# A change to a kernel

A Trainium2 kernel in Tile for eight cores. Each change is traced through the code before it is run; then its result is given, and at the end why.

## The inputs

From the reference program:

~~~python
D_MODEL = 1024
BATCH = 1
SEQ = 1024
DEPTH = 2
A_HEADS = 8
A_HEAD_DIM = 64
A_WIDTH = A_HEADS * A_HEAD_DIM
A_KV_RANK = 128
IDX_HEADS = 8
IDX_DIM = 64
TOPK_MAX = 256
Q_BLOCK = 128
POOL_WINDOWS = (2, 4, 8, 16)
POOL_WIDTH = D_MODEL - A_WIDTH
POOL_GROUP = POOL_WIDTH // len(POOL_WINDOWS)
EVEN_SPLITS = (A_WIDTH, A_WIDTH + A_KV_RANK, A_WIDTH + A_KV_RANK + IDX_HEADS * IDX_DIM, A_WIDTH + A_KV_RANK + IDX_HEADS * IDX_DIM + IDX_DIM, A_WIDTH + A_KV_RANK + IDX_HEADS * IDX_DIM + IDX_DIM + IDX_HEADS)
EVEN_IN = EVEN_SPLITS[-1] + POOL_WIDTH
C_HEADS = 8
C_HEAD_DIM = 128
C_WIDTH = C_HEADS * C_HEAD_DIM
CONV_WIDTH = 4
CHUNK = 64
ODD_SPLITS = (3 * C_WIDTH, 4 * C_WIDTH, 4 * C_WIDTH + C_HEADS)
ODD_IN = 4 * C_WIDTH + 2 * C_HEADS
D_FF = 4 * D_MODEL
N_EVEN = (DEPTH + 1) // 2
N_ODD = DEPTH // 2
ROPE_THETA = 10000.0
NORM_EPS = 1e-6
NEG_SCORE = -1e30
kernel_name = 'hybrid_dsa_pool_gdn_trunk'
~~~

The reference program's inputs, by name, type and shape, before any split over the cores:

~~~text
x: bfloat16 [1, 1024, 1024]
mix_norm: bfloat16 [2, 1024]
mlp_norm: bfloat16 [2, 1024]
w_ff1: bfloat16 [2, 1024, 4096]
w_ff2: bfloat16 [2, 4096, 1024]
ev_w_in: bfloat16 [1, 1024, 1736]
ev_kv_norm: bfloat16 [1, 128]
ev_w_uk: bfloat16 [1, 128, 64]
ev_w_uv: bfloat16 [1, 128, 64]
ev_pool_w: bfloat16 [1, 4, 128, 128]
ev_pool_scale: bfloat16 [1, 512]
ev_w_out: bfloat16 [1, 1024, 1024]
od_w_in: bfloat16 [1, 1024, 4112]
od_conv_w: bfloat16 [1, 4, 3072]
od_a_log: bfloat16 [1, 8]
od_dt_bias: bfloat16 [1, 8]
od_o_norm: bfloat16 [1, 128]
od_w_out: bfloat16 [1, 1024, 1024]
final_norm: bfloat16 [1024]
~~~

## The kernel

This version passes the check below. Parts that the changes do not touch are left out, as marked.

~~~python
from statistics import NormalDist
import numpy as np
import ml_dtypes
import concourse.bass as bass
from concourse import mybir
BF = mybir.dt.bfloat16
F = mybir.dt.float32
A = mybir.AluOpType
AF = mybir.ActivationFunctionType
X = mybir.AxisListType.X
ALL8 = [list(range(8))]
BIG = 1.0e30
# ... lines 13 to 19 left out
def _tables():
# ... lines 21 to 29 left out
    ta[:, 65] = np.where(pos < 256, -0.5 * BIG, 3.0e38)
# ... lines 31 to 54 left out
    steps = np.broadcast_to((4.0 * 0.5 ** np.arange(NITER + 1)).astype(np.float32)[None, :], (128, NITER + 1)).copy()
    b = ml_dtypes.bfloat16
    return ta, pt.reshape(8, 144, 512).astype(b), cb.reshape(128, 1536).astype(b), cf, steps
def kernel(tc, ins, outs):
    nc = tc.nc
    V, S, G, T, D = nc.vector, nc.scalar, nc.gpsimd, nc.tensor, nc.sync
# ... lines 61 to 67 left out
    def after(inst, dep):
        tc.add_manual_dep(inst.ins, dep.ins.name, mybir.DependencyInfo(mybir.DependencyClass.Sync, mybir.DependencyReason.DATA), reason="gate")
# ... lines 70 to 75 left out
    def gather(dst, src):
        with tc.collective(replica_groups=ALL8, shared_outs=[dst], sems=1) as cc:
            (recv,) = cc.sems
            cc.remote_dma_broadcast_einops(dst, src, remote_sem=recv, repeat="R p f -> S p R f")
            cc.wait_inc(recv, 16, acquire=[dst])
    order = tc.manual_schedule(engines={mybir.EngineType.Activation, mybir.EngineType.Pool})
    with order, tc.sbuf_pool(name="cst", bufs=1) as cst, tc.sbuf_pool(name="ring", bufs=1) as ring, tc.psum_pool(name="ps", bufs=1) as ps:
        def pA(name):
            return ps.tile([128, 1024], F, name=name, tag="A", bufs=2)
        def pB(name, dt=F):
            return ps.tile([128, 512], F, name=name, tag="B", bufs=4) if dt is F else ps.tile([128, 1024], BF, name=name, tag="B", bufs=4)
        gate = [None]
        def wchunk(name, dmas):
            t = ring.tile([128, 4096], BF, name=name, tag="w", bufs=RING)
            for o, i in dmas(t[:]):
                d = D.dma_start(out=o, in_=i)
                if gate[0] is not None:
                    after(d, gate[0])
                    gate[0] = None
# ... lines 95 to 107 left out
        def rpow(out, in_, p, scale=1.0):
            S.activation(out=out, in_=in_, func=AF.Ln, bias=epst[0:out.shape[0], :], scale=scale)
            S.activation(out=out, in_=out, func=AF.Exp, scale=p)
# ... lines 111 to 124 left out
        ident = cb[:, 0, :]
# ... lines 126 to 139 left out
        def evac_h(hp, co, l):
            if l == 0:
                V.tensor_copy(out=hT[:, co, :], in_=reg(hp, co))
            else:
                V.tensor_tensor(out=hT[:, co, :], in0=reg(hp, co), in1=hT[:, co, :], op=A.add)
            S.activation(out=hg[:, co, :], in_=hT[:, co, :], func=AF.Copy, scale=vecs[:, 16 + 8 * l + co:17 + 8 * l + co])
        def ff1(l, w1, pool, mid_step):
# ... lines 147 to 149 left out
            for c in range(8):
# ... lines 151 to 154 left out
                rl = pool.tile([128, 512], F, name="rl", bufs=2)
# ... lines 156 to 160 left out
        def mlp_t(l, w1, w2, pool, done):
            r2 = pool.tile([128, 128], F, name="r2")
            def scale(sq):
# ... lines 164 to 166 left out
                V.tensor_scalar(out=r2[:], in0=rp[:, 0:128], scalar1=1.0 / 1024, scalar2=1e-6, op0=A.mult, op1=A.add)
                V.reciprocal(out=r2[:], in_=r2[:])
            aT = ff1(l, w1, pool, scale)
            for co in range(8):
# ... lines 171 to 174 left out
                t = pool.tile([128, 128], F, name="mot", bufs=2)
                V.tensor_tensor(out=t[:], in0=mo[:, 0:128], in1=r2[:], op=A.mult)
                V.tensor_tensor(out=hT[:, co, :], in0=hT[:, co, :], in1=t[:], op=A.add)
                done(co)
        with tc.sbuf_pool(name="att", bufs=1) as at:
# ... lines 180 to 206 left out
            G.iota(cmask[:, 0:1024], pattern=[[1, 1024]], base=0, channel_multiplier=0, allow_small_or_imprecise_dtypes=True)
            G.tensor_scalar(out=cmask[:, 0:1024], in0=cmask[:, 0:1024], scalar1=tab[:, 64:65], scalar2=-BIG, op0=A.is_gt, op1=A.mult)
            warm = at.tile([128, 512], BF, name="warm", tag="pr", bufs=3)
            V.memset(warm[:], 0.0)
            wps = pB("wps")
            for j in range(7):
                T.matmul(wps[:], lhsT=warm[:, 0:128], rhs=warm[:], start=True, stop=True)
            tp = pB("tp0", BF)
            vp0 = pB("vp0", BF)
            T.transpose(vp0[:, 0:16], rows[0:16, :], ident[0:16, 0:16])
            V.tensor_copy(out=g0[:], in_=vp0[:, 0:16])
            for k in range(8):
                T.transpose(tp[:, k * 128:(k + 1) * 128], x0[:, k * 128:(k + 1) * 128], ident)
            for j in range(4):
                T.matmul(wps[:], lhsT=x0[:, 0:128], rhs=x0[:, 0:512], start=True, stop=True)
            tpv = blk(tp[:])
            xg = at.tile([128, 8, 128], F, name="xg", tag="f32s", bufs=3)
            hnT = at.tile([128, 2, 8, 128], BF, name="hnT")
            for hf in range(2):
                sl = slice(hf * 4, hf * 4 + 4)
                V.tensor_tensor(out=xg[:, sl, :], in0=tpv[:, sl, :], in1=bc(g0[:, sl], 128), op=A.mult)
                S.copy(out=hnT[:, 0, sl, :], in_=xg[:, sl, :])
            for hf in range(2):
                sl = slice(hf * 4, hf * 4 + 4)
                V.tensor_tensor(out=hnT[:, 1, sl, :], in0=xg[:, sl, :], in1=hnT[:, 0, sl, :], op=A.subtract)
            scr = at.tile([128, 1024], BF, name="scr", tag="pr", bufs=3)
            ss = at.tile([128, 1], F, name="ss")
            rstd = at.tile([128, 1], F, name="rstd")
            S.activation(out=scr[:], in_=x0[:], func=AF.Square, scale=1.0 / 32, accum_out=ss[:])
            rpow(rstd[:], ss[:], -0.5)
            pqi = pB("pqi")
            for k in range(8):
                T.matmul(pqi[:, 0:512], lhsT=hnT[:, 0, k, :], rhs=wQI[:, k * 512:(k + 1) * 512], start=(k == 0), stop=False)
            pkv = pB("pkv")
            for z in range(2):
                for k in range(8):
                    T.matmul(pkv[:, 0:200], lhsT=hnT[:, z, k, :], rhs=wA[:, k, :], start=(k == 0 and z == 0), stop=(k == 7 and z == 1))
            kvs = at.tile([128, 200], F, name="kvs")
            V.tensor_scalar(out=kvs[:], in0=pkv[:, 0:200], scalar1=rstd[:], scalar2=None, op0=A.mult)
            wi = kvs[:, 192:200]
            def rope(dst, src, nh, eng, tmp_tag):
                cos = mid(tab[:, 0:32], nh)
                sin = mid(tab[:, 32:64], nh)
                t1 = at.tile([128, nh, 32], F, name="rt1" + tmp_tag)
                t2 = at.tile([128, nh, 32], F, name="rt2" + tmp_tag)
                s4 = src.rearrange("p (h d) -> p h d", h=nh)
                a, b = s4[:, :, 0:32], s4[:, :, 32:64]
                eng.tensor_tensor(out=t1[:], in0=a, in1=cos, op=A.mult)
                eng.tensor_tensor(out=t2[:], in0=b, in1=sin, op=A.mult)
                eng.tensor_tensor(out=dst[:, :, 0:32], in0=t1[:], in1=t2[:], op=A.subtract)
                eng.tensor_tensor(out=t1[:], in0=a, in1=sin, op=A.mult)
                eng.tensor_tensor(out=t2[:], in0=b, in1=cos, op=A.mult)
                eng.tensor_tensor(out=dst[:, :, 32:64], in0=t1[:], in1=t2[:], op=A.add)
            ev1 = at.tile([128, 8, 128], BF, name="ev1")
            ev2 = at.tile([128, 8, 192], BF, name="ev2")
            gs1 = at.tile([128, 128], BF, name="gs1")
            gs2 = at.tile([128, 192], BF, name="gs2")
            def pack(src, dst, nm):
                kr = at.tile([128, 1, 64], F, name="kr" + nm)
                kd = at.tile([128, 2, 64], BF, name="kd" + nm)
                eng = V if nm == "i" else G
                rope(kr, src, 1, eng, "k" + nm)
                eng.tensor_copy(out=kd[:, 0, :], in_=kr[:, 0, :])
                eng.tensor_tensor(out=kd[:, 1, :], in0=kr[:, 0, :], in1=kd[:, 0, :], op=A.subtract)
                kp = pB("kp" + nm, BF)
                T.transpose(kp[:, 0:128], kd[:].rearrange("p a d -> p (a d)"), ident)
                V.tensor_copy(out=dst, in_=kp[:, 0:128])
            css = at.tile([128, 1], F, name="css")
            crs = at.tile([128, 1], F, name="crs")
            cscr = at.tile([128, 128], BF, name="cscr")
            S.activation(out=cscr[:], in_=kvs[:, 0:128], func=AF.Square, scale=float(128 ** -0.5), accum_out=css[:])
            rpow(crs[:], css[:], -0.5)
            cn = at.tile([128, 128], F, name="cn")
            S.activation(out=cn[:], in_=kvs[:, 0:128], func=AF.Copy, scale=crs[:])
            pack(kvs[:, 128:192], gs1[:], "i")
            gather(ev1[:], gs1[:])
            vps = pB("vps", BF)
            T.transpose(vps[:, 0:46], rows[0:46, :], ident[0:46, 0:46])
            V.tensor_copy(out=vecs[:, 0:46], in_=vps[:, 0:46])
            kvn = vecs[:, 36:37]
            ctp = pB("ctp")
            T.transpose(ctp[:, 0:128], cn[:], identF)
            cT = at.tile([128, 128], F, name="cT")
            cTh = at.tile([128, 2, 128], BF, name="cTh")
            S.activation(out=cT[:], in_=ctp[:, 0:128], func=AF.Copy, scale=kvn)
            S.copy(out=cTh[:, 0, :], in_=cT[:])
            V.tensor_tensor(out=cTh[:, 1, :], in0=cT[:], in1=cTh[:, 0, :], op=A.subtract)
            for k in range(8):
                T.matmul(pqi[:, 0:512], lhsT=hnT[:, 1, k, :], rhs=wQI[:, k * 512:(k + 1) * 512], start=False, stop=(k == 7))
                if k == 4:
                    kps = pB("kps")
                    for z in range(2):
# ... lines 299 to 305 stand in the diff
                hl = at.tile([128, 2, 8, 2, 64], BF, name="hl")
                S.copy(out=hl[:, 0, :, 0, :], in_=qr[:])
                eng.tensor_copy(out=hl[:, 0, :, 1, :], in_=hl[:, 0, :, 0, :])
                eng.tensor_tensor(out=hl[:, 1, :, 0, :], in0=qr[:], in1=hl[:, 0, :, 0, :], op=A.subtract)
                eng.tensor_copy(out=hl[:, 1, :, 1, :], in_=hl[:, 1, :, 0, :])
                return hl
            def heads_T(hl, name, eng):
                qT = at.tile([128, 2, 8, 128], BF, name=name + "T")
                for z in range(2):
                    qps = pB(name + "tp", BF)
                    for hh in range(8):
                        T.transpose(qps[:, hh * 128:(hh + 1) * 128], hl[:, z, hh, :, :].rearrange("p a d -> p (a d)"), ident)
                    if z == 0 or eng is not V:
                        S.copy(out=qT[:, z, :, :].rearrange("p h t -> p (h t)"), in_=qps[:])
# ... lines 320 to 337 stand in the diff
            D.dma_start(out=ph[:].rearrange("p g t -> p (g t)"), in_=pt_d[bass.ds(pid, 1), 128:144, :].rearrange("a p f -> (a p) f"))
            D.dma_start(out=pw[:], in_=ins["ev_pool_w"][0].rearrange("g c d -> c g d"))
            D.dma_start(out=cb[:, 1:12, :].rearrange("p a b -> p (a b)"), in_=cb_d[:, 128:1536])
            for c in range(3):
                D.dma_start(out=crow[4 * c:4 * c + 4, :], in_=ins["od_conv_w"][0, :, bass.ds(pid * 128 + c * 1024, 128)])
            wo = [wchunk("wo%d" % j, full(ins["ev_w_out"][0, j * 512:(j + 1) * 512, :])) for j in range(2)]
            odw = ins["od_w_in"][0].rearrange("(k p) c -> p k c", p=128)
            for c in (1, 2, 0):
                D.dma_start(out=wh[:, :, c, :], in_=odw[:, :, bass.ds(pid * 128 + c * 1024, 128)])
            for c in range(2):
                D.dma_start(out=wba[:, :, c:c + 1], in_=odw[:, :, bass.ds(pid + 4096 + 8 * c, 1)])
            D.dma_start(out=hs2[:, 0:1], in_=ins["od_a_log"][0:1, bass.ds(pid, 1)].broadcast_to([128, 1]))
# ... lines 350 to 355 stand in the diff
                    for z in range(2):
                        T.matmul(sp[n][:] if hh % 3 == 2 else sp[:, n * 512:(n + 1) * 512], lhsT=qiT[:, z, hh, :], rhs=ev1[:, 4 * n:4 * n + 4, :], start=(z == 0), stop=(z == 1))
                rel = at.tile([128, 1024], F, name="rel", tag="f32s", bufs=3)
                if hh % 3 == 2:
                    for n in range(2):
# ... lines 361 to 369 stand in the diff
                    else:
                        V.scalar_tensor_tensor(out=acc[:, h_], in0=rel[:, h_], scalar=wi[:, hh:hh + 1], in1=acc[:, h_], op0=A.mult, op1=A.add)
            s2 = at.tile([128, 1], F, name="s2")
            sqj = at.tile([128, 256], BF, name="sqj")
            S.activation(out=sqj[:], in_=acc[:, 0:256], func=AF.Square, scale=1.0 / 16, accum_out=s2[:])
            s1 = at.tile([128, 1], F, name="s1")
            sig = at.tile([128, 1], F, name="sig")
            V.tensor_reduce(out=s1[:], in_=acc[:, 0:256], axis=X, op=A.add)
            V.tensor_scalar(out=s1[:], in0=s1[:], scalar1=1.0 / 256, scalar2=None, op0=A.mult)
            V.scalar_tensor_tensor(out=sig[:], in0=s1[:], scalar=s1[:], in1=s2[:], op0=A.mult, op1=A.subtract)
# ... lines 380 to 385 stand in the diff
                lp = pA("lp")
                for n in range(2):
                    for z in range(2):
                        T.matmul(lp[:, n * 512:(n + 1) * 512], lhsT=qT[:, z, hh, :], rhs=ev2[:, 4 * n:4 * n + 4, 0:128], start=(z == 0), stop=(z == 1))
                S.copy(out=slog[:, hh, :], in_=lp[:])
            yT = at.tile([128, 8, 128], BF, name="yT")
            xtp = pB("xtp", BF)
            for k in range(8):
                T.transpose(xtp[:, k * 16:(k + 1) * 16], xh[:, k * 128:(k + 1) * 128], ident[0:16, 0:16])
            cvp = pB("cvp", BF)
            T.transpose(cvp[:, 0:12], crow[:], ident[0:12, 0:12])
            S.copy(out=cvw[:], in_=cvp[:, 0:12])
            xhT = at.tile([128, 8, 16], BF, name="xhT")
            for k in range(8):
                S.activation(out=xhT[:, k, :], in_=xtp[:, k * 16:(k + 1) * 16], func=AF.Copy, scale=g0[:, k:k + 1])
            scrh = at.tile([16, 1024], BF, name="scrh", tag="pr", bufs=3)
            ssh = at.tile([16, 1], F, name="ssh")
            S.activation(out=scrh[:], in_=xh[:], func=AF.Square, scale=1.0 / 32, accum_out=ssh[:])
            rpow(ssh[:], ssh[:], -0.5)
            pu = pB("pu")
            puh = pB("puh")
            for k in range(8):
                T.matmul(pu[:], lhsT=hnT[:, 0, k, :], rhs=wU[:, k * 512:(k + 1) * 512], start=(k == 0), stop=(k == 7))
            for k in range(8):
                T.matmul(puh[0:16, :], lhsT=xhT[:, k, :], rhs=wU[:, k * 512:(k + 1) * 512], start=(k == 0), stop=(k == 7))
            us = at.tile([128, 512], BF, name="us")
            uh = at.tile([16, 512], BF, name="uh")
            S.activation(out=us[:], in_=pu[:], func=AF.Copy, scale=rstd[:])
            S.activation(out=uh[:], in_=puh[0:16, :], func=AF.Copy, scale=ssh[:])
            pps = pB("pps")
            for g in range(4):
                s_ = slice(g * 128, (g + 1) * 128)
                T.matmul(pps[:, s_], lhsT=us[:, s_], rhs=pt[:, g, :], start=True, stop=False)
                T.matmul(pps[:, s_], lhsT=uh[:, s_], rhs=ph[:, g, :], start=False, stop=True)
            pooled = at.tile([128, 512], BF, name="pooled")
            S.copy(out=pooled[:], in_=pps[:])
            ybp = pB("ybp")
            for g in range(4):
                s_ = slice(g * 128, (g + 1) * 128)
                T.matmul(ybp[:, s_], lhsT=pw[:, g, :], rhs=pooled[:, s_], start=True, stop=True)
            for g in range(4):
                S.activation(out=yT[:, 4 + g, :], in_=ybp[:, g * 128:(g + 1) * 128], func=AF.Copy, scale=vecs[:, 32 + g:33 + g])
            hp = pH("hp")
            for co in range(8):
                T.matmul(reg(hp, co), lhsT=x0[:, co * 128:(co + 1) * 128], rhs=ident, start=(co < 2), stop=False, skip_group_check=True)
                wout(hp, yT, wo, (4, 5, 6, 7), False, False, co)
            sm = at.tile([128, 1024], F, name="sm", tag="f32s", bufs=3)
            G.tensor_tensor(out=sm[:], in0=acc[:], in1=cmask[:, 0:1024], op=A.add)
            thr0 = at.tile([128, 1], F, name="thr0")
            V.scalar_tensor_tensor(out=thr0[:], in0=tab[:, 67:68], scalar=sig[:], in1=s1[:], op0=A.mult, op1=A.add)
            stp = at.tile([128, NITER + 1], F, name="stp")
            V.tensor_scalar(out=stp[:], in0=st[:], scalar1=sig[:], scalar2=None, op0=A.mult)
            sb = at.tile([128, 1024], BF, name="sb", tag="pr", bufs=3)
            V.scalar_tensor_tensor(out=sb[:], in0=acc[:], scalar=thr0[:], in1=cmask[:, 0:1024], op0=A.subtract, op1=A.add)
            thr = at.tile([128, 1], F, name="thr")
            V.memset(thr[:], 0.0)
            cnt = at.tile([128, 1], F, name="cnt")
            ge = at.tile([128, 1], F, name="ge")
            junk = at.tile([128, 1024], BF, name="junk", tag="pr", bufs=3)
            for it in range(NITER):
                V.tensor_scalar(out=junk[:], in0=sb[:], scalar1=thr[:], scalar2=0.0, op0=A.is_ge, op1=A.add, accum_out=cnt[:])
                V.tensor_scalar(out=ge[:], in0=cnt[:], scalar1=256.5, scalar2=stp[:, it:it + 1], op0=A.is_ge, op1=A.mult)
                V.scalar_tensor_tensor(out=thr[:], in0=ge[:], scalar=stp[:, it + 1:it + 2], in1=thr[:], op0=A.subtract, op1=A.add)
            V.scalar_tensor_tensor(out=thr[:], in0=stp[:, NITER:NITER + 1], scalar=1.0, in1=thr[:], op0=A.mult, op1=A.add)
            V.tensor_tensor(out=thr[:], in0=thr[:], in1=tab[:, 65:66], op=A.min)
            gsel = at.tile([128, 1040], F, name="gsel", tag="f32t")
            G.memset(gsel[:, 1024:1040], -PAD)
            V.tensor_scalar(out=junk[:], in0=sb[:], scalar1=thr[:], scalar2=0.0, op0=A.is_ge, op1=A.add, accum_out=cnt[:])
            V.scalar_tensor_tensor(out=gsel[:, 0:1024], in0=junk[:], scalar=-2.0 * BIG, in1=sm[:], op0=A.mult, op1=A.add)
            need = at.tile([128, 1], F, name="need")
            i8 = at.tile([128, 8], F, name="i8")
            cap = at.tile([128, 8], F, name="cap")
            G.iota(i8[:], pattern=[[1, 8]], base=0, channel_multiplier=0, allow_small_or_imprecise_dtypes=True)
            G.tensor_scalar(out=need[:], in0=cnt[:], scalar1=-1.0, scalar2=256.0, op0=A.mult, op1=A.add)
            G.tensor_tensor(out=need[:], in0=need[:], in1=tab[:, 66:67], op=A.mult)
            G.tensor_scalar(out=cap[:], in0=i8[:], scalar1=need[:], scalar2=-2.0 * PAD, op0=A.is_ge, op1=A.mult)
            G.tensor_scalar(out=cap[:], in0=cap[:], scalar1=PAD, scalar2=None, op0=A.add)
            m8 = at.tile([128, 8], F, name="m8")
            V.max(out=m8[:], in_=gsel[:, 0:1024])
            V.tensor_tensor(out=m8[:], in0=m8[:], in1=cap[:], op=A.min)
            V.match_replace(out=gsel[:], in_to_replace=m8[:], in_values=gsel[:], imm_value=-2.0 * BIG)
            mb = at.tile([128, 1024], BF, name="mb")
            V.tensor_scalar(out=mb[:], in0=gsel[:, 0:1024], scalar1=-1.5 * BIG, scalar2=-BIG, op0=A.is_gt, op1=A.mult)
# ... lines 469 to 486 stand in the diff
                if hh < 7:
# ... lines 488 to 494 stand in the diff
                else:
                    for n in range(2):
                        ptp = ps.tile([128, 1024], BF, name="ptp", tag="A", bufs=2)
                        for kb in range(4):
                            T.transpose(ptp[:, kb * 128:(kb + 1) * 128], pr[:, (4 * n + kb) * 128:(4 * n + kb + 1) * 128], ident)
                        V.tensor_copy(out=pT[:, 4 * n:4 * n + 4, :].rearrange("p k t -> p (k t)"), in_=ptp[:, 0:512])
                for kb in range(8):
                    T.matmul(yps[:, (hh % 2) * 64:(hh % 2 + 1) * 64], lhsT=pT[:, kb, :], rhs=ev2[:, kb, 128:192], start=(kb == 0), stop=(kb == 7))
            def pair(j, yps, last):
                ya = at.tile([128, 2, 64], BF, name="ya", bufs=2)
                V.reciprocal(out=rs[:, 2 * j:2 * j + 2], in_=sums[:, 2 * j:2 * j + 2])
                V.tensor_tensor(out=ya[:], in0=yps[:, 0:128].rearrange("p (h d) -> p h d", h=2), in1=bc(rs[:, 2 * j:2 * j + 2], 64), op=A.mult)
                ytp = pB("ytp", BF)
                T.transpose(ytp[:, 0:128], ya[:].rearrange("p a d -> p (a d)"), ident)
                V.tensor_copy(out=yT[:, j, :], in_=ytp[:, 0:128])
                for co in range(8):
# ... lines 511 to 521 stand in the diff
                if hh % 2 == 1:
                    pair(hh // 2, yps, hh == 7)
        with tc.sbuf_pool(name="gdn", bufs=1) as gd:
            hs = gd.tile([128, 2], F, name="hs")
            dg = gd.tile([128, 12, 128], BF, name="dg")
            for j in range(12):
                G.tensor_scalar(out=dg[:, j, :], in0=ident, scalar1=cvw[:, j:j + 1], scalar2=None, op0=A.mult)
            zz = [[gd.tile([128, 4, 128], BF, name="zz%d_%d" % (lv, g)) for g in range(2)] for lv in range(6)]
            for lv in range(6):
                for g in range(2):
                    G.tensor_copy(out=zz[lv][g][:], in_=mid(ident, 4))
            evf = [gd.tile([128, 8, 64 * len(p_)], F, name="evh%d" % q) for q, p_ in enumerate(PIECES)]
            snf = [gd.tile([128, 64 * len(p_)], F, name="snd%d" % q) for q, p_ in enumerate(PIECES)]
            evh = [e[:].bitcast(BF) for e in evf]
            snd = [e[:].bitcast(BF) for e in snf]
            rsn = gd.tile([128, 129], F, name="rsn")
            rev = gd.tile([128, 8, 129], F, name="rev")
            rb = rev[:, :, 0:128]
            rc = rev[:, :, 128]
            def hnt(k, r0, r1_):
                q, i = PIECE[k]
                return evh[q][:, r0:r1_, i * 128:(i + 1) * 128]
            def proj_k(ks, ns=(0, 1)):
                for n in ns:
                    for k in ks:
                        T.matmul(kp_[n][:], lhsT=wh[:, k, 1, :], rhs=hnt(k, 4 * n, 4 * n + 4), start=(k == 0), stop=(k == 7))
            with tc.sbuf_pool(name="mlp0", bufs=1) as mp:
                w2a = load_w2(0)
                sqn = mp.tile([128, 8, 128], BF, name="sqn")
                stn = []
                kp_ = []
                col = tc.collective(replica_groups=ALL8, shared_outs=[e[:] for e in evf] + [rev[:]], sems=len(PIECES) + 1)
                cc = []
                def stat(co):
                    if co == 0:
                        stn.append(pB("stn"))
                    T.matmul(stn[0][:, 0:128], lhsT=ones, rhs=sqn[:, co, :], start=(co == 0), stop=(co == 7), skip_group_check=True)
                    T.matmul(stn[0][:, 128:129], lhsT=sqn[:, co, :], rhs=ones[:, 0:1], start=False, stop=(co == 7), skip_group_check=True)
                def send(dst, src, i):
                    cc[0].remote_dma_broadcast_einops(dst, src, remote_sem=cc[0].sems[i], repeat="R p f -> S p R f")
                def done0(co):
                    q, i = PIECE[co]
                    S.activation(out=snd[q][:, i * 128:(i + 1) * 128], in_=hT[:, co, :], func=AF.Copy, scale=vecs[:, 8 + co:9 + co])
                    V.tensor_tensor(out=sqn[:, co, :], in0=hT[:, co, :], in1=hT[:, co, :], op=A.mult)
                    if not cc:
                        cc.append(col.__enter__())
                    if i == len(PIECES[q]) - 1:
                        send(evf[q][:], snf[q][:], q)
                    if co == 6:
                        cc[0].wait_inc(cc[0].sems[0], 16, acquire=[evf[0][:]])
                    if co > 0:
                        stat(co - 1)
                    if co == 7:
                        kp_.extend([pB("kp0"), pB("kp1")])
                        proj_k((0, 1))
                        stat(7)
                        rpow(rsn[:], stn[0][:, 0:129], -0.5, scale=1.0 / 1024)
                        send(rev[:], rsn[:], len(PIECES))
                        for q, e in list(enumerate(evf + [rev]))[1:]:
                            cc[0].wait_inc(cc[0].sems[q], 16, acquire=[e[:]])
                        col.__exit__(None, None, None)
                mlp_t(0, w1a, w2a, mp, done0)
            G.tensor_copy(out=hs[:], in_=hs2[:])
            gt2 = gd.tile([128, 1], F, name="gt2")
            gate[0] = G.tensor_copy(out=gt2[:], in_=rev[:, 0, 0:1])
            wo2 = [wchunk("wp%d" % j, full(ins["od_w_out"][0, j * 512:(j + 1) * 512, :])) for j in range(2)]
            wz = [wchunk("wz%d" % j, cols(ins["od_w_in"][0, :, 3072 + j * 512:3072 + (j + 1) * 512])) for j in range(2)]
            w1b = load_w1(1, 0, 5)
            with tc.sbuf_pool(name="gdn2", bufs=1) as g2, tc.manual_schedule(engines={mybir.EngineType.PE, mybir.EngineType.DVE}):
                bap = pB("bap")
                gcp = pA("gcp")
                vqp = {2: pA("vp_")}
                xp = [g2.tile([128, 1028], BF, name="xp%d" % c) for c in range(3)]
                for c in range(3):
                    G.memset(xp[c][:, 0:3], 0.0)
                def pj(c, n):
                    return kp_[n][:] if c == 1 else vqp[c][:, n * 512:(n + 1) * 512]
                def proj(c, ks, ns=(0, 1)):
                    for n in ns:
                        for k in ks:
# ... lines 602 to 625 left out
                V.tensor_scalar(out=ax[:], in0=ba[:, 1, :], scalar1=hs[:, 1:2], scalar2=0.0, op0=A.add, op1=A.max)
                evac_p(1, 1)
                ea = g2.tile([128, 1], F, name="ea")
                S.activation(out=ea[:], in_=hs[:, 0:1], func=AF.Exp)
                S.activation(out=na[:, 1, :], in_=ba[:, 1, :], func=AF.Abs, bias=hs[:, 1:2])
                S.activation(out=na[:, 0, :], in_=ba[:, 0, :], func=AF.Abs)
                S.activation(out=na[:], in_=na[:], func=AF.Exp, scale=-1.0)
                S.activation(out=na[:], in_=na[:], func=AF.Ln, bias=1.0)
                gl = g2.tile([128, 8], F, name="gl")
                V.tensor_tensor(out=gl[:], in0=ax[:], in1=na[:, 1, :], op=A.add)
# ... lines 636 to 644 left out
                for n in range(2):
                    cpk.append(pB("cpk"))
                    conv(1, cpk[n][:], n)
                    ek.append(g2.tile([128, 512], F, name="ek%d" % n))
                    S.activation(out=ek[n][:], in_=cpk[n][:], func=AF.Tanh, scale=0.5)
                def k_silu(n):
                    V.scalar_tensor_tensor(out=ksT[n][:], in0=ek[n][:], scalar=1.0, in1=cpk[n][:], op0=A.add, op1=A.mult)
# ... lines 652 to 654 left out
                S.activation(out=beta[:], in_=lnb[:], func=AF.Exp)
# ... lines 656 to 684 left out
                def inv_k(g):
                    h_ = slice(4 * g, 4 * g + 4)
                    V.tensor_scalar(out=ks2[:, h_], in0=ssk[:, h_], scalar1=4e-6, scalar2=None, op0=A.add)
# ... lines 688 to 692 left out
                def pe_decay(g):
                    d1p[g] = pB("d1p")
                    for n in range(4):
                        T.matmul(d1p[g][:, n * 128:(n + 1) * 128], lhsT=ident, rhs=cb[:, 2, :], start=(n == 0), stop=False, skip_group_check=True)
                    for n in range(4):
                        row_sums(d1p[g], n, 4 * g + n, True)
                def exp_d1(g):
                    for n in range(4):
                        S.activation(out=D1[g][:, n, :], in_=d1p[g][:, n * 128:(n + 1) * 128], func=AF.Exp, bias=ngc[:, 4 * g + n:4 * g + n + 1])
                kks = g2.tile([128, 4, 128], BF, name="kks")
                def system(g):
                    for n in range(4):
# ... lines 705 to 708 left out
                        else:
                            S.activation(out=kks[:, n, :], in_=src, func=AF.Copy, scale=rib[:, m:m + 1])
                    if g == 1:
                        V.tensor_tensor(out=LT[g][:], in0=kks[:], in1=D1[g][:], op=A.mult)
                    V.tensor_tensor(out=LT[g][:], in0=LT[g][:], in1=mid(ident, 4), op=A.subtract)
                    V.tensor_tensor(out=xT[g][:], in0=LT[g][:], in1=mid(cb[:, 4, :], 4), op=A.mult)
                def base(g):
                    xp2 = pB("xp2", BF)
                    for n in range(4):
                        T.transpose(xp2[:, n * 128:(n + 1) * 128], xT[g][:, n, :], ident)
# ... lines 719 to 746 left out
                G.memset(pw_[:, 0:8], 0.5)
# ... lines 748 to 773 left out
                S.activation(out=fb[:], in_=gc[:], func=AF.Exp)
                G.tensor_scalar(out=fb[:], in0=fb[:], scalar1=-1.0, scalar2=None, op0=A.mult)
                def act_small():
                    S.activation(out=el[:], in_=el[:], func=AF.Exp)
                    S.activation(out=egl[:], in_=gls[:], func=AF.Exp)
                    G.tensor_tensor(out=gq[:, :, 0, :], in0=mid(ident, 8), in1=bc(egl[:], 128), op=A.mult)
                def act_egb(n):
                    S.activation(out=egb[:, n * 512:(n + 1) * 512], in_=gp[:, n * 512:(n + 1) * 512], func=AF.Exp)
                def pe_kn():
                    ktm = pB("ktm", BF)
                    for n in range(8):
                        T.transpose(ktm[:, n * 128:(n + 1) * 128], ksT[n // 4][:, (n % 4) * 128:(n % 4 + 1) * 128], ident)
                    S.copy(out=kn[:].rearrange("p n t -> p (n t)"), in_=ktm[:])
                    G.tensor_tensor(out=vk[:, :, 1, :], in0=kn[:], in1=bc(fb[:], 128), op=A.mult)
                    G.tensor_tensor(out=kdat[:, :, 0, :], in0=kn[:], in1=bc(el[:], 128), op=A.mult)
                    G.tensor_tensor(out=ks2[:], in0=ks2[:], in1=pw_[:, 0:8], op=A.pow)
                    for g in range(2):
                        G.tensor_tensor(out=D2[:, 4 * g:4 * g + 4, :], in0=D1[g][:], in1=mid(ident, 4), op=A.add)
# ... lines 792 to 800 left out
                def act_v():
                    for n in range(2):
                        S.activation(out=vs[:, n * 512:(n + 1) * 512], in_=hold["v"][:, n * 512:(n + 1) * 512], func=AF.Silu)
                        eng = V if n == 0 else G
# ... lines 805 to 845 left out
                for lv in range(6):
# ... lines 847 to 858 left out
                    for g in range(2):
# ... lines 860 to 868 left out
                        S.copy(out=half(xT[g][:], 1), in_=nt[:, 0:256].rearrange("p (m s) -> p m s", s=sz))
# ... lines 870 to 875 left out
                def prod_v(u):
# ... lines 877 to 880 left out
                    for n in range(2):
# ... lines 882 to 884 left out
                        else:
                            S.activation(out=dst, in_=src, func=AF.Copy, scale=sc)
                def prod_q(u):
                    mq = pB("mq")
                    for n in range(2):
                        m = 2 * u + n
                        s_ = slice(n * 256, (n + 1) * 256)
                        T.matmul(mq[:, s_], lhsT=ident, rhs=gq[:, m, :, :].rearrange("p a d -> p (a d)"), start=True, stop=False)
# ... lines 893 to 896 left out
                    else:
                        S.copy(out=dst, in_=mq[:])
# ... lines 899 to 908 left out
                for n in range(2):
                    G.tensor_tensor(out=sqq[:, n * 512:(n + 1) * 512], in0=qsT[:, n * 512:(n + 1) * 512], in1=qsT[:, n * 512:(n + 1) * 512], op=A.mult)
# ... lines 911 to 913 left out
                osq = g2.tile([128, 128], BF, name="osq", bufs=2)
# ... lines 915 to 918 left out
                def square_o(n):
                    S.activation(out=osq[:], in_=ops_[n], func=AF.Square, accum_out=oss[:, n:n + 1])
                    V.tensor_copy(out=og[:, n, :], in_=ops_[n])
                for n in range(8):
# ... lines 923 to 925 left out
                    if n < 7:
# ... lines 927 to 930 left out
                        sn = g2.tile([128, 128], BF, name="sn", bufs=3)
                        V.tensor_copy(out=sn[:], in_=bp[:, 0:128])
                        St.append(sn)
# ... lines 934 to 938 left out
                    ops_.append(o_)
                    square_o(n)
                    pe_z(n // 2, range(4 * (n % 2), 4 * (n % 2) + 4))
                    if n == 3:
# ... lines 943 to 945 left out
                        V.tensor_scalar(out=ssq[:], in0=nrq[:, 0:8], scalar1=1e-6, scalar2=128e-6, op0=A.add, op1=A.mult)
                for sl in (slice(0, 6), slice(6, 8)):
                    V.scalar_tensor_tensor(out=fo[:, sl], in0=oss[:, sl], scalar=1.0 / 128, in1=ssq[:, sl], op0=A.mult, op1=A.add)
                    S.activation(out=fo[:, sl], in_=fo[:, sl], func=AF.Ln)
                    S.activation(out=fo[:, sl], in_=fo[:, sl], func=AF.Exp, scale=-0.5)
                for m in range(8):
                    if m in (1, 3, 7):
                        S.activation(out=ob[:, m, :], in_=og[:, m, :], func=AF.Copy, scale=fo[:, m:m + 1])
# ... lines 954 to 961 left out
                gate[0] = G.tensor_copy(out=gt3[:], in_=oal[:, 0, 0:1])
# ... lines 963 to 969 left out
                for j in range(7):
                    T.matmul(wrm[:, 0:512], lhsT=ident, rhs=ksT[0][:], start=True, stop=True)
                oT = g2.tile([128, 8, 128], BF, name="oT")
                for hf in range(2):
                    otp = pB("otp", BF)
                    for k in range(4):
                        T.transpose(otp[:, k * 128:(k + 1) * 128], oal[:, 4 * hf + k, :], ident)
# ... lines 977 to 984 left out
        with tc.sbuf_pool(name="mlp1", bufs=1) as mp:
# ... lines 986 to 999 left out
            def token_major(sq):
# ... lines 1001 to 1003 left out
                V.tensor_scalar(out=r2[:], in0=rp[:, 0:1], scalar1=1.0 / 1024, scalar2=1e-6, op0=A.mult, op1=A.add)
# ... lines 1005 to 1008 left out
                for n in range(2):
                    S.copy(out=hk[:, n * 512:(n + 1) * 512], in_=htp[:, n * 512:(n + 1) * 512])
            aT = ff1(1, w1b, mp, token_major)
            table(LNEXP)
            with tc.collective(replica_groups=ALL8, shared_outs=[yaf[:, :, 64 * p_[0]:64 * (p_[-1] + 1)] for p_ in PIECES] + [rsc[:]], sems=len(PIECES) + 1) as cc:
                for i, p_ in enumerate(PIECES):
# ... lines 1015 to 1020 left out
                    V.scalar_tensor_tensor(out=hk[:, sl], in0=mo[:, 0:w], scalar=r2[:], in1=hk[:, sl], op0=A.mult, op1=A.add)
                    sj = mp.tile([128, 256], BF, name="sj", bufs=2)
                    S.activation(out=sj[:, 0:w], in_=hk[:, sl], func=AF.Square, scale=1.0 / 32, accum_out=sso[:, i:i + 1])
# ... lines 1024 to 1026 left out
                V.tensor_reduce(out=sst[:], in_=sso[:], axis=X, op=A.add)
# ... lines 1028 to 1032 left out
            for r in range(8):
                if r in (1, 4, 7):
                    S.activation(out=yo[:, r, :], in_=yal[:, r, :], func=AF.Copy, scale=rsc[:, r, :])
# ... lines 1036 to 1038 left out
~~~

## The check

Each version is built for the chip and then run in the instruction-level simulator with its race detector on. The run must end, and the outputs must be finite and agree with the reference within bounds. A version can fail by a data race, a semaphore race, a deadlock, NaN or inf, wrong values, a read of memory that it has not written, or a refusal by the build. The simulator fills memory that was never written with NaN and refuses most reads of bytes that still belong to an earlier tile. Tile gives a tile its slot at its first write; tiles of one tag take their slots in the order in which the code first writes them, while other ready work may be reordered; a deadlock over slots is found when the kernel is built. The race detector takes semaphore waits and drains, with what follows from them, as order. Queue order serves between TensorE's matmuls and transposes, except in the row-tile case below; on another engine it does not order a compute instruction's write after an earlier compute instruction's read, whatever the distance. It also counts as data races, when nothing orders them, two engines on one PSUM bank and 32-partition quadrant, reads included; two matmuls from different row tiles of one tiling mode into one bank and quadrant; and two Pool instructions in which different Q7 cores both read or both write the same 16 partitions, the cores being counted from each operand's start partition. A wait on an engine's compute instruction covers its earlier compute instructions. Most reads of SBUF or PSUM bytes last written under another tensor's name are refused, padding included.

## Change 1, to the kernel above

~~~diff
--- before.py
+++ after.py
@@ -299,7 +299,6 @@
                         T.matmul(kps[:, 0:128], lhsT=cTh[:, z, :], rhs=wk2[:], start=(z == 0), stop=(z == 1))
                     kk = at.tile([128, 128], F, name="kk")
                     V.tensor_copy(out=kk[:], in_=kps[:, 0:128])
-                    S.copy(out=gs2[:, 128:192], in_=kk[:, 64:128])
             def heads_rope(pp, eng):
                 qr = at.tile([128, 8, 64], F, name="qr")
                 rope(qr, pp, 8, eng, "q")
@@ -320,18 +319,20 @@
                     else:
                         V.tensor_copy(out=qT[:, z, :, :].rearrange("p h t -> p (h t)"), in_=qps[:])
                 return qT
+            pqs = at.tile([128, 512], F, name="pqs")
+            for j in range(24):
+                T.matmul(wps[:, 0:128], lhsT=ident, rhs=cscr[:], start=True, stop=True)
+            qi_hl = heads_rope(pqi[:, 0:512], V)
+            qiT = heads_T(qi_hl, "qi", V)
+            S.copy(out=gs2[:, 128:192], in_=kk[:, 64:128])
+            pack(kk[:, 0:64], gs2[:, 0:128], "k")
+            gather(ev2[:], gs2[:])
+            gt = at.tile([128, 1], BF, name="gt")
+            gate[0] = G.tensor_copy(out=gt[:], in_=ev2[:, 0, 0:1])
             pq = pB("pq")
             for k in range(8):
                 for z in range(2):
                     T.matmul(pq[:, 0:512], lhsT=hnT[:, z, k, :], rhs=wQ[:, k * 512:(k + 1) * 512], start=(k == 0 and z == 0), stop=(k == 7 and z == 1))
-            pqs = at.tile([128, 512], F, name="pqs")
-            qi_hl = heads_rope(pqi[:, 0:512], V)
-            pack(kk[:, 0:64], gs2[:, 0:128], "k")
-            gather(ev2[:], gs2[:])
-            gt = at.tile([128, 1], BF, name="gt")
-            gate[0] = G.tensor_copy(out=gt[:], in_=ev2[:, 0, 0:1])
-            qiT = heads_T(qi_hl, "qi", V)
-            S.activation(out=pqs[:], in_=pq[:, 0:512], func=AF.Copy, scale=rstd[:])
             wU = wchunk("wU", cols(win[:, 1224:1736]))
             D.dma_start(out=xh[:], in_=ins["x"][0].rearrange("(a b) c -> a b c", b=16)[bass.ds((pid * 8 + 63) & 63, 1), :, :].rearrange("a b c -> (a b) c"))
             D.dma_start(out=pt[:].rearrange("p g t -> p (g t)"), in_=pt_d[bass.ds(pid, 1), 0:128, :].rearrange("a p f -> (a p) f"))
@@ -350,6 +351,7 @@
             D.dma_start(out=hs2[:, 1:2], in_=ins["od_dt_bias"][0:1, bass.ds(pid, 1)].broadcast_to([128, 1]))
             w1a = load_w1(0)
             acc = at.tile([128, 1024], F, name="acc")
+            rels = []
             for hh in range(8):
                 sp = [pB("sp0"), pB("sp1")] if hh % 3 == 2 else pA("sp")
                 for n in range(2):
@@ -361,9 +363,12 @@
                         S.activation(out=rel[:, n * 512:(n + 1) * 512], in_=sp[n][:], func=AF.Relu)
                 else:
                     S.activation(out=rel[:], in_=sp[:], func=AF.Relu)
+                if hh == 1:
+                    S.activation(out=pqs[:], in_=pq[:, 0:512], func=AF.Copy, scale=rstd[:])
                 if hh == 4:
                     q_hl = heads_rope(pqs[:], G)
-                for n in range(2):
+                rels.append(rel)
+                for n in ((0, 1) if hh < 6 else (0,)):
                     h_ = slice(n * 512, (n + 1) * 512)
                     if hh == 0:
                         V.tensor_scalar(out=acc[:, h_], in0=rel[:, h_], scalar1=wi[:, 0:1], scalar2=None, op0=A.mult)
@@ -380,6 +385,8 @@
             V.tensor_scalar(out=sig[:], in0=sig[:], scalar1=-1.0, scalar2=1e-30, op0=A.mult, op1=A.max)
             S.activation(out=sig[:], in_=sig[:], func=AF.Ln)
             S.activation(out=sig[:], in_=sig[:], func=AF.Exp, scale=0.5)
+            for hh in (6, 7):
+                V.scalar_tensor_tensor(out=acc[:, 512:1024], in0=rels[hh][:, 512:1024], scalar=wi[:, hh:hh + 1], in1=acc[:, 512:1024], op0=A.mult, op1=A.add)
             qT = heads_T(q_hl, "q", G)
             slog = at.tile([128, 8, 1024], F, name="slog")
             for hh in range(8):
@@ -469,18 +476,28 @@
             sums = at.tile([128, 9], F, name="sums")
             rs = at.tile([128, 8], F, name="rs")
             def soft(hh):
-                ml = at.tile([128, 1024], F, name="ml", tag="f32s", bufs=3)
-                mx = at.tile([128, 1], F, name="mx", bufs=4)
-                V.tensor_tensor_reduce(out=ml[:], in0=slog[:, hh, :], in1=mb[:], scale=1.0, scalar=-3.0e38, op0=A.add, op1=A.max, accum_out=mx[:])
+                ml = slog[:, hh, :]
+                mx = at.tile([128, 1], F, name="mx", bufs=8)
+                if hh in (4, 7):
+                    G.tensor_tensor(out=ml, in0=ml, in1=mb[:], op=A.add)
+                    mt = at.tile([128, 512], F, name="mt", bufs=2)
+                    G.tensor_tensor(out=mt[:], in0=ml[:, 0:512], in1=ml[:, 512:1024], op=A.max)
+                    for w in (256, 128):
+                        G.tensor_tensor(out=mt[:, 0:w], in0=mt[:, 0:w], in1=mt[:, w:2 * w], op=A.max)
+                    V.tensor_reduce(out=mx[:], in_=mt[:, 0:128], axis=X, op=A.max)
+                else:
+                    V.tensor_tensor_reduce(out=ml, in0=ml, in1=mb[:], scale=1.0, scalar=-3.0e38, op0=A.add, op1=A.max, accum_out=mx[:])
+                return ml, mx
+            def soft2(hh, ml, mx):
                 nmx = at.tile([128, 1], F, name="nmx", bufs=4)
-                G.tensor_scalar(out=nmx[:], in0=mx[:], scalar1=-0.125, scalar2=None, op0=A.mult)
+                S.mul(out=nmx[:], in_=mx[:], mul=-0.125)
                 pr = at.tile([128, 1024], BF, name="pr", tag="pr", bufs=3)
                 if hh < 7:
-                    S.activation(out=pr[:], in_=ml[:], func=AF.Exp, scale=0.125, bias=nmx[:], accum_out=sums[:, hh:hh + 1])
+                    S.activation(out=pr[:], in_=ml, func=AF.Exp, scale=0.125, bias=nmx[:], accum_out=sums[:, hh:hh + 1])
                 else:
                     for n in range(2):
                         S.activation(out=pr[:, n * 512:(n + 1) * 512], in_=ml[:, n * 512:(n + 1) * 512], func=AF.Exp, scale=0.125, bias=nmx[:], accum_out=sums[:, 7 + n:8 + n])
-                    G.tensor_tensor(out=sums[:, 7:8], in0=sums[:, 7:8], in1=sums[:, 8:9], op=A.add)
+                    V.tensor_tensor(out=sums[:, 7:8], in0=sums[:, 7:8], in1=sums[:, 8:9], op=A.add)
                 return pr
             def value(hh, pr, yps):
                 pT = at.tile([128, 8, 128], BF, name="pT", bufs=3)
@@ -488,7 +505,7 @@
                     ptp = ps.tile([128, 1024], BF, name="ptp", tag="A", bufs=2)
                     for kb in range(8):
                         T.transpose(ptp[:, kb * 128:(kb + 1) * 128], pr[:, kb * 128:(kb + 1) * 128], ident)
-                    if hh < 3:
+                    if hh in (1, 3):
                         S.copy(out=pT[:].rearrange("p k t -> p (k t)"), in_=ptp[:])
                     else:
                         V.tensor_copy(out=pT[:].rearrange("p k t -> p (k t)"), in_=ptp[:])
@@ -511,11 +528,14 @@
                     wout(hp, yT, wo, (j,), False, last, co)
                     if last:
                         evac_h(hp, co, 0)
-            prs = {0: soft(0), 1: soft(1)}
+            mls = {hh: soft(hh) for hh in (4, 7, 0, 1)}
+            prs = {hh: soft2(hh, *mls[hh]) for hh in (0, 1)}
             yps = None
             for hh in range(8):
                 if hh + 2 < 8:
-                    prs[hh + 2] = soft(hh + 2)
+                    if hh + 2 not in mls:
+                        mls[hh + 2] = soft(hh + 2)
+                    prs[hh + 2] = soft2(hh + 2, *mls[hh + 2])
                 if hh % 2 == 0:
                     yps = pB("yps")
                 value(hh, prs.pop(hh), yps)
~~~

### Trace

1. The hunks, in order.
- Hunk 1 removes the ScalarE copy into `gs2[:, 128:192]` from the `k == 4` block.
- Hunk 2 adds 24 matmuls on `wps[:, 0:128]` from `ident` and `cscr`. It runs `heads_rope(pqi)` and `heads_T(qi)` first, then the `gs2` copy, `pack`, `gather` and the gate. `pq` (tag B) comes after them, and its evacuation to `pqs` leaves this place.
- Hunks 3 and 4 add the list `rels`, evacuate `pq` at `hh == 1`, and skip half 1 of `acc` for `hh` 6 and 7.
- Hunk 5 adds the two skipped updates after `sig`.
- Hunk 6 makes `ml` a view of `slog`, gives `mx` 8 buffers, adds a Pool max tree in `mt` (2 buffers), splits off `soft2`, and moves `nmx` to ScalarE and the `sums` add to VectorE.
- Hunk 7 moves the ScalarE evacuation of `pT` to `hh` 1 and 3.
- Hunk 8 calls `soft` in the order 4, 7, 0, 1 and the rest in the loop.

2. The `gs2` copy. `kk` is bound inside the `k == 4` branch, which runs, so the Python name exists afterwards. `V.tensor_copy(out=kk[:], in_=kps[:, 0:128])` writes all 128 columns before the ScalarE read of 64:128. The send needs `gs2` 0:128 from `pack` and 128:192 from the moved copy. Both stand above `gather(ev2[:], gs2[:])`, so the source is fully written.

3. The warming matmuls. `cscr` is bf16 [128,128], written by the Square activation; `ident` is bf16 [128,128]. The output is 128 fp32 columns of the `wps` bank, each a closed group, and nobody reads it. Operands are legal. The cost is that `wps` stays live much longer in tag B. Does that starve four slots?
First writes run: `wps` s0, `vp0` s1, `tp0` s2, `pqi` s3. `vp0` frees after the `g0` copy and `tp0` after the two `xg` halves. `pkv`, `kpi`, `vps`, `ctp` and `kps` then pass through two slots, with `wps` and `pqi` held.
Each of the five ends in an evacuation that needs no later B tile: `kvs`, `gs1`, `vecs`, `cT`, `kk`. The second `pqi` pass needs `hnT` and `wQI` only. The 24 matmuls need `cscr`, which follows from `kvs`. So `wps` and `pqi` both get released before `qitp` could be stuck. Two slots suffice; no cycle.

4. ScalarE and Pool run in code order here. On ScalarE after `cTh`: the `hl` copy, the `qT` copy for z = 0, the `gs2` copy, then Relu. The `hl` copy waits for the VectorE rope on `pqi`, and the `qT` copy waits for transposes of `hl`. Neither needs `ev2` or `pq`. Pool has the rope of `pack "k"`, the gather and `gt`; its inputs are `kk` and the moved copy. Both gathers keep the order `ev1`, `ev2` on every core. No circular wait appears.

5. `pq` now lives from its matmuls to `hh == 1`. Can the score tiles block it? For `hh` 0 and 1 `sp` uses tag A, so Relu 0 and 1 need no B slot. The activation into `pqs` follows Relu 1 in ScalarE order, and the B tiles `sp0`, `sp1` at `hh == 2` need two slots beside `pq` out of four. The read `heads_rope(pqs[:], G)` at `hh == 4` comes after the write, and Pool reads SBUF there, not PSUM. `wQ` is released by the `pq` matmuls, which wait for none of the later weight loads. The rope temporaries `qr` and `hl` are reused only after `heads_T(qi)` has read them, and that call now stands even earlier.

6. The deferred halves. Tag `f32s` has 3 slots: `xg` 0, `rel0` 1, `rel1` 2, `rel2` 0, … `rel5` 0, `rel6` 1, `rel7` 2, `sm` 0. `rel6` and `rel7` are read late, but `sm` takes the slot of `rel5`, which the loop has finished with. `ml` no longer takes from this tag.
For `hh` 0 to 5 both halves are updated; for 6 and 7 half 0 in the loop and half 1 in hunk 5, with the same `wi` column. The statistics read `acc[:, 0:256]` only. `sm` and `sb`, which read all 1024 columns, come after. The sums have the same terms in the same order.

7. `soft` in place. `slog[:, hh, :]` is written once by ScalarE and used for nothing after the softmax, so overwriting it with the masked row is harmless. The VectorE form reads and writes the same elements at equal offsets, fp32 plus bf16, so no shifted overlap arises.
For 4 and 7, Pool adds `mb`, then takes the maximum 1024 to 512, 512 to 256, 256 to 128, and VectorE reduces 128 to 1. All 1024 columns are covered. The Pool operands are SBUF and start at partition 0, so every core touches its own 16 partitions only. Successive writes of `mt` depend on the previous result, and Tile orders them with semaphores; the two `mt` tiles have two slots and never recycle.

8. `mx` has eight tiles in eight slots, so early maxima of 4 and 7 survive until their `soft2`. `nmx` is a ScalarE multiply of [128,1] in SBUF by an immediate, legal, and its four slots recycle after the Exp. Loop: `hh` 0 makes 2; `hh` 2 finds 4 in `mls`; `hh` 5 finds 7. No key is missing. `sums[:, 7:8]` is added on VectorE after both accumulations and before `pair` takes its reciprocal.

9. Slots in the loop. Tag `pr` runs on through `sb`, `junk`, then `pr0` onward in three slots; `pr3` waits for the transposes of `pr0`. ScalarE order is `soft2(3)`, copy of `pT` 1, `soft2(4)`, `soft2(5)`, copy of `pT` 3, `soft2(6)`. `pr5` needs `pr2` transposed, which needs a tag A slot; even with only one free, `ptp1` was released by the earlier copy 1. `pr6` needs `ptp3`, after `ptp2` is copied by VectorE. Neither waits for a later ScalarE instruction. The order closes.

10. Space. The growth is 2 × 2 KiB for `mt` plus four small `mx` slots. `RING` and many tiles are in left-out lines, so no total can be formed.

11. Forecast. No write, read or slot traced above leads to a failure. The riskiest change is the long life of `wps` beside `pqi` in tag B. It closes because `cscr` depends only on `kvs`, and each passing tile is evacuated by an instruction that needs no later slot. The remaining doubt is the unseen SBUF total.

Verdict before the run: it passes the check (chance of passing: 83 in 100).

### Result

The version was refused by the build.

~~~text
AssertionError: tensor_tensor on nc.gpsimd: max with in0 dt.float32, in1 dt.float32 and out dt.float32 has no Pool-engine datapath: with a floating-point out the Pool engine runs only pow, or add, subtract and mult on floating-point inputs (neuron-cc: NCC_IBIR766 "the Pool engine only supports pow/add/subtract/mult for float TensorTensor", or NCC_IXCG966 / NCC_IXCG083 when in0 is a 32- or 64-bit integer); use nc.vector.tensor_tensor
~~~

## Trying a fix

The message refuses a `tensor_tensor` on `nc.gpsimd` with op `max` and float32 `in0`, `in1` and `out`: with a floating-point out, Pool runs only pow, or add, subtract and mult on floating-point inputs. `mls` calls `soft(4)` first. Its Pool add of `mb` is allowed; the next line, `G.tensor_tensor(out=mt[:], ... op=A.max)`, has exactly the refused form, all three operands being float32. The loop over `w` in (256, 128) repeats the slip, and `soft(7)` would meet both. Hunk 6 brought these lines. A repair has to supply the maximum over 1024 columns on an engine that has it. VectorE already reduces 128 columns here; giving it all of `ml` removes both refused lines and `mt`, while the masked add stays on Pool.

~~~diff
--- before.py
+++ after.py
@@ -481,9 +481,5 @@
                 if hh in (4, 7):
                     G.tensor_tensor(out=ml, in0=ml, in1=mb[:], op=A.add)
-                    mt = at.tile([128, 512], F, name="mt", bufs=2)
-                    G.tensor_tensor(out=mt[:], in0=ml[:, 0:512], in1=ml[:, 512:1024], op=A.max)
-                    for w in (256, 128):
-                        G.tensor_tensor(out=mt[:, 0:w], in0=mt[:, 0:w], in1=mt[:, w:2 * w], op=A.max)
-                    V.tensor_reduce(out=mx[:], in_=mt[:, 0:128], axis=X, op=A.max)
+                    V.tensor_reduce(out=mx[:], in_=ml, axis=X, op=A.max)
                 else:
                     V.tensor_tensor_reduce(out=ml, in0=ml, in1=mb[:], scale=1.0, scalar=-3.0e38, op0=A.add, op1=A.max, accum_out=mx[:])
~~~

Pool keeps only the add, which it supports with float32 and bf16 inputs, as `pack` already does with subtract. The reduce reads all 1024 masked columns after that add, so `mx` holds the same maximum. Dropping `mt` saves 4 KiB per partition, leaving only small growth in `mx`. The refusal came before `soft2` was built, so `S.mul` or the later slot order could still hide a fault; neither shows one in the printed lines. Chance of passing: 82 in 100.

The patched version passed the check.

The run confirms that the build accepts the masked add on Pool with the maximum on VectorE, and that `S.mul` and the later slots hide no fault that the check finds; the patched version was not run on a chip. The patch cures the fault. It gives up Pool's part of the max tree: VectorE now reduces 1024 columns for heads 4 and 7 instead of 128.

## Why change 1 failed

The deciding rule comes from the build's message: Pool has no datapath for a floating-point two-tensor maximum. The other printed Pool `tensor_tensor` calls use add, subtract, mult or pow. Before the change the row maximum stood inside `V.tensor_tensor_reduce` on VectorE, with `op1=A.max`, so no printed Pool call had to form one.

On a chip. The build refuses this version, so no program exists and nothing reaches a chip.

The trace in hindsight. Step 7 went wrong. It took up the branch for `hh in (4, 7)` and closed it with "The Pool operands are SBUF and start at partition 0". That tests memory and partitions, but not whether Pool can execute `op=A.max` on float32. Legality of the ALU operation was assumed.

The printed kernel gave a warning in the operations that its `G.tensor_tensor` calls use. That pattern only raises the question; the rule itself comes from the message.

Step 4 is also loose: it gives Pool "the rope of `pack "k"`, the gather and `gt`" but leaves out the `kd` copy and subtract that `pack` also issues on `G`. That does not alter its conclusion. Step 5 is loose too where it has `heads_T(qi)` read `qr`: that call reads only `hl`, and `qr` is read inside `heads_rope`; the reuse is still ordered.

The slot findings of steps 3, 5 and 9 concern lines that the patched version keeps, and it passed with them. Step 11 misplaced the risk: it named the long life of `wps` and the unseen SBUF total, while the refusal came from the Pool maximum that step 7 had let through.

To carry over. When a change moves elementwise work to Pool, check the ALU operation together with its dtypes, besides memory and partitions: by this build's message a float `tensor_tensor` there may only be pow, add, subtract or mult, so a float two-tensor max belongs on VectorE.
